# A change to a kernel

A Trainium2 kernel in Tile. Each change is traced through the code before it is run; then its result is given, and at the end why.

## The inputs

From the reference program:

~~~python
D_MODEL = 1024
BATCH = 1
SEQ = 1024
DEPTH = 2
N_MIXERS = 2
N_ATTN_LAYERS = (DEPTH + 1) // 2
N_HGRN_LAYERS = DEPTH // 2
ATT_HEADS = 16
ATT_HEAD_DIM = 64
ATT_KV_HEADS = 2
Q_LORA_RANK = 256
IDX_HEADS = 8
IDX_DIM = 128
INDEX_TOPK = 256
Q_BLOCK = 128
ATT_KV_DIM = ATT_KV_HEADS * ATT_HEAD_DIM
ATT_IN_DIM = Q_LORA_RANK + 2 * ATT_KV_DIM + IDX_DIM + IDX_HEADS
HGRN_EXPAND = 128
HGRN_HEADS = D_MODEL // HGRN_EXPAND
HGRN_F_DIM = HGRN_HEADS * HGRN_EXPAND
HGRN_V_DIM = D_MODEL // HGRN_HEADS
HGRN_CHUNK = 64
HGRN_IN_DIM = 2 * HGRN_F_DIM + D_MODEL + D_MODEL
D_FF = -(-8 * D_MODEL // (3 * 256)) * 256
ROPE_THETA = 500000.0
ATT_ROT_DIM = ATT_HEAD_DIM // 4
IDX_ROT_DIM = IDX_DIM // 4
DEEPNORM_ALPHA = (2 * DEPTH) ** 0.25
DEEPNORM_BETA = (8 * DEPTH) ** -0.25
LN_EPS = 1e-5
RMS_EPS = 1e-6
kernel_name = "dsa_hgrn2_interleaved_deepnorm"
~~~

The reference program's inputs, by name, type and shape:

~~~text
x: float32 [1, 1024, 1024]
positions: int32 [1, 1024]
att_w_in: float32 [1, 1024, 648]
att_g_cq: float32 [1, 256]
att_w_uq: float32 [1, 256, 1024]
att_w_iq: float32 [1, 256, 1024]
att_g_ik: float32 [1, 128]
att_b_ik: float32 [1, 128]
att_w_o: float32 [1, 1024, 1024]
hgrn_lb_logits: float32 [2, 1024]
hgrn_w_in: float32 [1, 1024, 4096]
hgrn_g_norm: float32 [1, 128]
hgrn_w_o: float32 [1, 1024, 1024]
ffn_w_gate: float32 [2, 1024, 2816]
ffn_w_up: float32 [2, 1024, 2816]
ffn_w_down: float32 [2, 2816, 1024]
ln_g: float32 [2, 2, 1024]
ln_b: float32 [2, 2, 1024]
~~~

## The kernel

This version passes the check below. Parts that the changes do not touch are left out, as marked.

~~~python
import math
from contextlib import ExitStack, contextmanager
import numpy as np
import concourse.bass as bass
from concourse import mybir
F32 = mybir.dt.float32
F32R = mybir.dt.float32r
BF16 = mybir.dt.bfloat16
F16 = mybir.dt.float16
I32 = mybir.dt.int32
U8 = mybir.dt.uint8
U16 = mybir.dt.uint16
AF = mybir.ActivationFunctionType
ALU = mybir.AluOpType
PSUM = bass.MemoryType.PSUM
P = 128
T = 1024
D = 1024
NT = T // P
KD = D // P
DFF = 2816
NFF = DFF // P
ALPHA = 4.0**0.25
LN_EPS = 1e-5
RMS_EPS = 1e-6
# ... lines 26 to 30 left out
    rest = decimal.Decimal("0.159154943091895335768883763372514362034459645740456448747667")
    parts = []
    for _ in range(4):
        e = math.floor(math.log2(float(rest)))
        scale = decimal.Decimal(2) ** (11 - e)
# ... lines 36 to 40 left out
class Core:
# ... lines 42 to 44 left out
        self.small = pools["small"]
        self.big = self.wa = self.gbp = None
        self.ident = ident
        self.resid = None
        self.n = 0
    @contextmanager
    def psum(self):
        tc = self.tc
        with (
            tc.tile_pool(name=self.name("psA"), bufs=4, space=PSUM, reuse_waits="tile") as self.psA,
            tc.tile_pool(name=self.name("psB"), bufs=2, space=PSUM, reuse_waits="tile") as self.psB,
            tc.tile_pool(name=self.name("psC"), bufs=2, space=PSUM, reuse_waits="tile") as self.psC,
        ):
            yield
    def name(self, s):
        self.n += 1
        return f"{s}_{self.n}"
    def tile(self, pool, shape, dt, tag, **kw):
        return pool.tile(shape, dt, tag=tag, name=self.name(tag), **kw)
    def ps_a(self):
        return [self.tile(self.psA, [P, 512], F32, "A") for _ in range(2)]
    def ps_b(self):
# ... lines 67 to 78 stand in the diff
        mm(out, a[0], b[1], start=False, stop=False)
        mm(out, a[1], b[0], start=False, stop=last)
    def rsqrt(self, x, n, scale, eps, tag):
        nc, v = self.nc, self.nc.vector
        h = self.tile(self.small, [P, n], F32, tag + "h")
        y = self.tile(self.small, [P, n], F32, tag + "y")
        t = self.tile(self.small, [P, n], F32, tag + "t")
        v.tensor_scalar(h, x, scale, eps, op0=ALU.mult, op1=ALU.add)
        v.tensor_scalar(y.bitcast(I32), h.bitcast(I32), -0.5, 1597463007.0, op0=ALU.mult, op1=ALU.add)
        for _ in range(3):
            v.tensor_tensor(t, y, y, op=ALU.mult)
            v.scalar_tensor_tensor(t, t, -0.5, h, op0=ALU.mult, op1=ALU.mult)
            v.scalar_tensor_tensor(y, t, 1.5, y, op0=ALU.add, op1=ALU.mult)
        return y
    def layer_norm(self, ts, g, b, engs=None):
# ... lines 94 to 96 left out
        for i, t in enumerate(ts):
            r = self.resid[:, t, :]
            st = self.tile(self.small, [P, 2, 6], F32, "lnst")
            for c in range(2):
                v.bn_stats(st[:, c, :], r[:, c * 512 : (c + 1) * 512])
            v.bn_aggr(mv[:, i, :], st.rearrange("p a b -> p (a b)"))
        rs = self.rsqrt(mv[:, :, 1], n, 1.0, LN_EPS, f"ln{n}")
        mr = self.tile(self.small, [P, n], F32, f"lnmr{n}")
        v.scalar_tensor_tensor(mr, mv[:, :, 0], -1.0, rs, op0=ALU.mult, op1=ALU.mult)
        for i, t in enumerate(ts):
            r = self.resid[:, t, :]
# ... lines 108 to 133 stand in the diff
            for c in range(2):
                ps = self.ps_c() if c or tail is not None else self.ps_b()
                for i, (h, w) in enumerate(parts):
                    ht = tuple(x[:, (off + n) * P : (off + n + 1) * P] for x in h)
                    wt = tuple(x[:, c * 512 : (c + 1) * 512] for x in w)
                    self.mm3(ps, ht, wt, i == 0, i == len(parts) - 1)
                r = self.resid[:, t, c * 512 : (c + 1) * 512]
                if first:
                    v.scalar_tensor_tensor(r, r, ALPHA, ps, op0=ALU.mult, op1=ALU.add)
                else:
                    v.tensor_tensor(r, r, ps, op=ALU.add)
            if tail is not None:
                tail(t)
    def row(self):
        return self.tile(self.gbp, [P, D], F32, "gb", bufs=2)
    def load_gb(self, g, b):
        gb = [self.row() for _ in range(2)]
# ... lines 151 to 355 stand in the diff
        self.nc.sync.dma_start(pt, pos)
        self.nc.sync.dma_start(it, inv.partition_broadcast(P))
        return pt, it
    def rope_tables(self, cp, wp, pt, it):
        nc, v = self.nc, self.nc.vector
        n = NT * 16
        pf = self.tile(wp, [P, NT], F32, "posf")
# ... lines 363 to 398 left out
    def rope(self, eng, pool, tag, x, half, cos, sin):
        nh = x.shape[1]
        shape = [P, nh, 2, half]
        xv = x.rearrange("p n (j h) -> p n j h", j=2)
# ... lines 403 to 405 left out
        eng.tensor_tensor(tmp, xv, bc(sin), op=ALU.mult)
        eng.tensor_tensor(xv, xv, bc(cos), op=ALU.mult)
        eng.tensor_tensor(xv[:, :, 0, :], xv[:, :, 0, :], tmp[:, :, 1, :], op=ALU.subtract)
        eng.tensor_tensor(xv[:, :, 1, :], xv[:, :, 1, :], tmp[:, :, 0, :], op=ALU.add)
    def split(self, hi, lo, x):
        self.nc.scalar.copy(hi, x)
        self.nc.vector.tensor_tensor(lo, x, hi.bitcast(F32), op=ALU.subtract)
    ORDER = (3, 4, 5, 2, 1, 7, 6)
    def raw(self, shape):
# ... lines 415 to 434 stand in the diff
        how = {1: (b11, b22, ALU.add), 2: b11, 3: (b12, b22, ALU.subtract), 4: (b21, b11, ALU.subtract), 5: b22,
               6: (b11, b12, ALU.add), 7: (b21, b22, ALU.add)}
        hi, lo = self.parts(self.xp, [P, 4, 256], n, "x")
        src = how[n]
        eng = gp if n in (4, 2, 7) else v
        if not isinstance(src, tuple):
            nc.scalar.copy(hi, src)
            eng.tensor_tensor(lo, src, hi.bitcast(F32), op=ALU.subtract)
        elif n in (6, 7):
            dst = b12 if n == 6 else b21
            v.tensor_tensor(dst, src[0], src[1], op=src[2])
            nc.scalar.copy(hi, dst)
            eng.tensor_tensor(lo, dst, hi.bitcast(F32), op=ALU.subtract)
        else:
            for i in range(2):
                sl = slice(2 * i, 2 * i + 2)
                x = self.raw([P, 2, 256])
                v.tensor_tensor(x, src[0][:, sl, :], src[1][:, sl, :], op=src[2])
# ... lines 453 to 462 stand in the diff
        how = {1: (a11, a22, ALU.add), 2: (a21, a22, ALU.add), 3: a11, 4: a22, 5: (a11, a12, ALU.add),
               6: (a21, a11, ALU.subtract), 7: (a12, a22, ALU.subtract)}
        hi, lo = self.parts(self.wp, [P, 512], n, "w")
# ... lines 466 to 581 stand in the diff
        with (
            tc.tile_pool(name="kv", bufs=1, side="right") as kvp,
            tc.tile_pool(name="qd", bufs=1, space=bass.MemoryType.DRAM) as qd,
        ):
            s = self.att = type("Att", (), {})()
            s.a = a
# ... lines 588 to 597 left out
            with (
                tc.tile_pool(name="cs", bufs=1) as csp,
                tc.tile_pool(name="at", bufs=1, reuse_waits="tile") as tp,
# ... lines 601 to 604 left out
            rp = ctx.enter_context(tc.tile_pool(name="res", bufs=1, reuse_waits="tile"))
            self.resid = self.tile(rp, [P, NT, D], F32, "resid")
            self.gbp = ctx.enter_context(tc.tile_pool(name="gb", bufs=1, reuse_waits="tile"))
            with (
                tc.tile_pool(name="wo", bufs=1, reuse_waits="tile") as self.big,
                tc.tile_pool(name="bt", bufs=1, reuse_waits="tile") as bp,
                tc.tile_pool(name="psL", bufs=2, space=PSUM, reuse_waits="tile") as s.psL,
                tc.tile_pool(name="psI", bufs=1, space=PSUM, reuse_waits="tile") as s.psI,
                tc.tile_pool(name="psT", bufs=2, space=PSUM, reuse_waits="tile") as s.psT,
                tc.tile_pool(name="psO", bufs=2, space=PSUM, reuse_waits="tile") as s.psO,
                tc.tile_pool(name="psW", bufs=1, space=PSUM, reuse_waits="tile") as s.psW,
# ... lines 616 to 621 left out
        nc, v, gp, s = self.nc, self.nc.vector, self.nc.gpsimd, self.att
        a = s.a
        IN = 648
        xs, xin = {}, {}
# ... lines 626 to 629 left out
        pos, inv = self.rope_load(tp, a["pos"], a["inv"])
        wq, wk = [
            [tuple(self.tile(ap, [P, 1024], F32R, f"{n}{c}{k}") for c in "hl") for k in range(2)]
# ... lines 633 to 636 left out
        slots = [(tp, "qx", 2)] * 2 + [(s.sel, f"sc{i}", 1) for i in (3, 2, 1, 0)]
        def raw(i, n):
            pool, tag, bufs = slots[i % len(slots)]
            return self.tile(pool, [P, n], F32, tag, bufs=bufs)
# ... lines 641 to 644 left out
        gcq = self.tile(ap, [P, 256], F32, "gcq")
        gik = self.tile(ap, [P, P], F32, "gik")
        bik = self.tile(ap, [P, P], F32, "bik")
        for d, n in ((gcq, "gcq"), (gik, "gik"), (bik, "bik")):
            nc.sync.dma_start(d, a[n].partition_broadcast(P))
        def part(h, l, r, eng=gp):
# ... lines 651 to 694 left out
            sq = self.tile(tp, [P, 2], F32, "sq", bufs=2)
# ... lines 696 to 705 left out
            kk = self.tile(tp, [P, 2, 2, 2, 64], F32, "kk")
# ... lines 707 to 798 left out
        S = (j + 1) * P
        return (1, S) if S <= 512 else (2, S // 2)
    def index(self, j):
        nc, v, gp, s = self.nc, self.nc.vector, self.nc.gpsimd, self.att
        bp = s.sel
        nch, n = self.chunks(j)
        S = nch * n
        sc = self.tile(bp, [P, S], F32, f"sc{j % 4}")
        def load(k):
            raw = self.tile(bp, [P, P], F32, "itr", bufs=2)
            nc.sync.dma_start(raw, s.ids[j][:, k, :])
            it = [self.tile(bp, [P, P], F32R, f"it{i}", bufs=3) for i in range(2)]
            nc.scalar.copy(it[0], raw)
            gp.tensor_tensor(it[1], raw, it[0].bitcast(F32), op=ALU.subtract)
            return it
# ... lines 814 to 846 left out
        nc, v, gp, s = self.nc, self.nc.vector, self.nc.gpsimd, self.att
# ... lines 848 to 881 left out
        hi = cand.bitcast(F32)
# ... lines 883 to 922 left out
        self.norms = []
        nc, v, gp, s = self.nc, self.nc.vector, self.nc.gpsimd, self.att
        wo, gb = [], []
        oh, ol = [[self.tile(self.big, [P, 4, T], F32R, f"{n}{i}") for i in range(2)] for n in ("xh", "xl")]
        def load(k):
            nc.sync.dma_start(self.resid[:, k, :], s.a["w_o"][k])
# ... lines 929 to 941 left out
        s.idx_ps = lambda: self.tile(s.psI, [P, 512], F32, "I")
# ... lines 943 to 980 left out
        raw = self.tile(bp, [P, 4, P], F32, "qr", bufs=2)
# ... lines 982 to 992 left out
        S = nch * n
        hh = gi * 8 + h
# ... lines 995 to 1008 left out
        nc.scalar.activation(p, p, AF.Exp, bias=nm, scale=-1.0, accum_out=sm[:, h : h + 1])
        for s0 in range(0, j + 1, 4):
            m = min(4, j + 1 - s0)
            pt = self.tile(s.psT, [P, 512], F32, "T")
# ... lines 1013 to 1026 left out
    def heads_out(self, bp, gi, po, sm, oth, otl):
# ... lines 1028 to 1036 left out
        of = o.rearrange("p h d -> p (h d)")
        pt = self.tile(self.att.psO, [P, 512], F32, "O").rearrange("p (k c) -> p k c", k=4)
# ... lines 1039 to 1041 left out
    def att_out(self, j, o, wo, gb):
        for c in range(2):
            pw = self.tile(self.att.psW, [P, 512], F32, "W")
            for k in range(KD):
                ws = tuple(w[:, c * 512 : (c + 1) * 512] for w in wo[k])
                self.mm3(pw, (o[0][:, k, :], o[1][:, k, :]), ws, k == 0, k == KD - 1)
                if k % 2:
                    yield
            r = self.resid[:, j, c * 512 : (c + 1) * 512]
            self.nc.vector.scalar_tensor_tensor(r, r, ALPHA, pw, op0=ALU.mult, op1=ALU.add)
# ... lines 1052 to 1058 stand in the diff
        tc.tile_pool(name="const", bufs=1) as cp,
        tc.tile_pool(name="small", bufs=2) as small,
        ExitStack() as ctx,
    ):
        idt = cp.tile([P, P], F32, name="ident")
        nc.sync.dma_start(idt, ident)
        c = Core(tc, dict(small=small), idt)
        a = dict(pos=pos, inv=inv, gcq=gcq, gik=gik, bik=bik, w_in=w_in, w_uq=w_uq, w_iq=w_iq, w_o=w_o)
# ... lines 1067 to 1078 stand in the diff
             "0x1.fa8b84p-14", "0x1.be2188p-15", "0x1.88ec22p-16", "0x1.5a0f4ep-17", "0x1.30c94ep-18"]
def _layout(inputs):
    i = {k: np.asarray(v) for k, v in inputs.items()}
    def cols(w, n):
        lead = w.shape[:-2]
        w = w.reshape(*lead, KD, P, -1, n)
        m = len(lead)
# ... lines 1086 to 1096 stand in the diff
        x=i["x"][0],
        ident=np.eye(P, dtype=np.float32),
        lvl=lvl,
        inv=np.array([float.fromhex(f) for f in _INV_FREQ], np.float32),
        pos=i["positions"].reshape(NT, P).T,
        gcq=i["att_g_cq"][0],
        gik=i["att_g_ik"][0],
        bik=i["att_b_ik"][0],
        w_in=i["att_w_in"][0].reshape(KD, P, -1),
        w_uq=i["att_w_uq"][0].reshape(2, P, D),
# ... lines 1107 to 1116 stand in the diff
        lnb=i["ln_b"],
    )
def kernel(**inputs):
    import numpy as _np
    import concourse.bacc as _bacc
    import concourse.tile as _tile
# ... lines 1123 to 1127 left out
    for name in _ARGS:
        a = _np.ascontiguousarray(laid[name])
        arrays[f"in_{name}_dram"] = a
        args.append(nc.dram_tensor(f"in_{name}_dram", a.shape, _mybir.dt.from_np(a.dtype), kind="ExternalInput").ap())
    for i, (shape, dtype) in enumerate(_OUTS):
        dt = _mybir.dt.from_np(_np.dtype(dtype))
        args.append(nc.dram_tensor(f"out_{i}_dram", shape, dt, kind="ExternalOutput").ap())
# ... lines 1135 to 1140 left out
~~~

## The check

Each version is built for the chip and then run in the instruction-level simulator with its race detector on. The run must end, and the outputs must be finite and agree with the reference within bounds. A version can fail by a data race, a semaphore race, a deadlock, NaN or inf, wrong values, a read of memory that it has not written, or a refusal by the build. The simulator fills memory that was never written with NaN and refuses most reads of bytes that still belong to an earlier tile. Tile gives a tile its slot at its first write; tiles of one tag take their slots in the order in which the code first writes them, while other ready work may be reordered; a deadlock over slots is found when the kernel is built.

## Change 1, to the kernel above

~~~diff
--- before.py
+++ after.py
@@ -67,12 +67,6 @@
         return self.tile(self.psB, [P, 512], F32, "B")
     def ps_c(self):
         return self.tile(self.psC, [P, 512], F32, "C")
-    def alloc_xT(self):
-        self.xh, self.xl = zip(
-            *([self.tile(self.big, [P, 4, T], F32R, f"x{c}{i}") for c in "hl"] for i in range(2))
-        )
-    def xt(self, k, lo, hi):
-        return self.xh[k // 4][:, k % 4, lo:hi], self.xl[k // 4][:, k % 4, lo:hi]
     def mm3(self, out, a, b, first, last):
         mm = self.nc.tensor.matmul
         mm(out, a[0], b[0], start=first, stop=False)
@@ -108,26 +102,15 @@
             self.nc.scalar.activation(r, r, AF.Identity, bias=mr[:, i : i + 1], scale=rs[:, i : i + 1])
             (engs[i] if engs else self.nc.gpsimd).tensor_tensor(r, r, g, op=ALU.mult)
             v.tensor_tensor(r, r, b, op=ALU.add)
-    def transpose_x(self, t):
-        for i in range(2):
-            ps = self.ps_b().rearrange("p (k c) -> p k c", k=4)
-            for k in range(4):
-                c = (4 * i + k) * P
-                self.nc.tensor.transpose(ps[:, k, :], self.resid[:, t, c : c + P], self.ident)
-            hi = self.xh[i][:, :, t * P : (t + 1) * P]
-            lo = self.xl[i][:, :, t * P : (t + 1) * P]
-            self.nc.scalar.copy(hi, ps)
-            self.nc.vector.tensor_tensor(lo, ps, hi.bitcast(F32), op=ALU.subtract)
-    def weight(self, pool, src, tag, raw, kt=None, eng=None):
+    def weight(self, parts, src, raw, eng=None):
         nc = self.nc
-        hi = self.tile(pool, [P, 1024], F32R, tag + "h")
-        lo = self.tile(pool, [P, 1024], F32R, tag + "l")
-        nc.sync.dma_start(raw, src)
-        nc.scalar.copy(hi, raw)
-        (eng or nc.gpsimd).tensor_tensor(lo, raw, hi.bitcast(F32), op=ALU.subtract)
-        if kt is None:
-            return hi, lo
-        return tuple(w.rearrange("p (a b) -> p a b", a=kt) for w in (hi, lo))
+        n = D // len(raw)
+        for i, x in enumerate(raw):
+            sl = slice(i * n, (i + 1) * n)
+            nc.sync.dma_start(x, src[:, sl])
+            nc.scalar.copy(parts[0][:, sl], x)
+            (eng or nc.gpsimd).tensor_tensor(parts[1][:, sl], x, parts[0][:, sl].bitcast(F32), op=ALU.subtract)
+        return parts
     def down(self, parts, tiles, first, tail, off=0):
         v = self.nc.vector
         for n, t in enumerate(tiles):
@@ -151,205 +134,6 @@
         for d, src in zip(gb, (g, b)):
             self.nc.sync.dma_start(d, src.partition_broadcast(P))
         return gb
-    def proj(self, out, w, lo, hi):
-        for k in range(KD):
-            self.mm3(out, (w[0][:, k, :], w[1][:, k, :]), self.xt(k, lo, hi), k == 0, k == KD - 1)
-    def hgrn(self, lbl, wqf, wig, wo, gn, lvl, g, b, norms):
-        nc, tc, v = self.nc, self.tc, self.nc.vector
-        HB = 512
-        NB = HB // P
-        with ExitStack() as ctx:
-            def pool(name, bufs=1):
-                return ctx.enter_context(tc.tile_pool(name=name, bufs=bufs, reuse_waits="tile"))
-            self.big, self.wa = pool("xT"), pool("wa", 4)
-            vps, hps, ops = [pool("hgv0")], [pool("hgh0")], [pool("hgo1")]
-            vps.append(pool("hgv1"))
-            hps.append(pool("hgh1"))
-            ops = [pool("hgo0")] + ops + [pool("hgo2")]
-            cp, dp, rp = pool("hgc"), pool("hgd"), pool("hgr")
-            NH = 8
-            self.alloc_xT()
-            for t in range(NT - len(norms)):
-                self.transpose_x(t)
-            lt = self.tile(cp, [P, 2, NH], F32, "lbl")
-            nc.sync.dma_start(lt, lbl)
-            gnt = self.tile(cp, [P, P], F32, "gnorm")
-            nc.sync.dma_start(gnt, gn.partition_broadcast(P))
-            lv = self.tile(cp, [P, 8, P], U8, "lvl")
-            lvi = self.tile(dp, [P, 8, P], I32, "dh")
-            nc.sync.dma_start(lvi, lvl)
-            v.tensor_copy(lv, lvi)
-            m = self.tile(cp, [P, NH], F32, "lbm")
-            v.tensor_tensor(m, lt[:, 0, :], lt[:, 1, :], op=ALU.max)
-            for i in range(2):
-                v.tensor_tensor(lt[:, i, :], lt[:, i, :], m, op=ALU.subtract)
-            nc.scalar.activation(lt, lt, AF.Exp)
-            v.tensor_tensor(m, lt[:, 0, :], lt[:, 1, :], op=ALU.add)
-            v.reciprocal(m, m)
-            for i in range(2):
-                v.tensor_tensor(lt[:, i, :], lt[:, i, :], m, op=ALU.mult)
-            lb = self.tile(cp, [P, NH], F32, "lb")
-            v.tensor_tensor(lb, lt[:, 0, :], lt[:, 1, :], op=ALU.add)
-            v.tensor_tensor(lb, lb, lt[:, 0, :], op=ALU.subtract)
-            oml = self.tile(cp, [P, NH], F32, "oml")
-            v.tensor_scalar(oml, lb, -1.0, 1.0, op0=ALU.mult, op1=ALU.add)
-            gb = None
-            todo = []
-            heads = {}
-            def load(h):
-                raw = self.row
-                if h == 0:
-                    slots = iter([self.tile(vp, [P, D], F32, tag) for vp in vps for tag in ("vt", "gs")])
-                    raw = lambda: next(slots)
-                qf = [self.weight(self.wa, wqf[i, h], "w", raw(), KD) for i in range(2)]
-                ig = [self.weight(self.wa, wig[h, i], "w", raw(), 4) for i in range(2)]
-                vt, gs = (self.tile(vps[h % 2], [P, NT, P], F32, tag) for tag in ("vt", "gs"))
-                heads[h] = qf, ig, vt, gs
-            def project(h, s):
-                if s == 0:
-                    load(h)
-                ps = self.ps_a()
-                for y, w in zip(ps, heads[h][0]):
-                    self.proj(y, w, s * HB, (s + 1) * HB)
-                return ps
-            def gates(h, s):
-                _, ig, vt, gs = heads[h]
-                ps = [y.rearrange("p (t j c) -> p t j c", t=2, j=2) for y in self.ps_a()]
-                for i in range(NB):
-                    t = NB * s + i
-                    for k in range(KD):
-                        w = ig[k // 4]
-                        self.mm3(
-                            ps[i // 2][:, i % 2],
-                            self.xt(k, t * P, (t + 1) * P),
-                            (w[0][:, k % 4, :], w[1][:, k % 4, :]),
-                            k == 0,
-                            k == KD - 1,
-                        )
-                for i, y in enumerate(ps):
-                    sl = slice(NB * s + 2 * i, NB * s + 2 * i + 2)
-                    nc.scalar.copy(vt[:, sl, :], y[:, :, 0, :])
-                    nc.scalar.activation(gs[:, sl, :], y[:, :, 1, :], AF.Sigmoid)
-                    v.tensor_tensor(gs[:, sl, :], gs[:, sl, :], y[:, :, 1, :], op=ALU.mult)
-                    gn2 = gnt.rearrange("p (o c) -> p o c", o=1).to_broadcast([P, 2, P])
-                    nc.gpsimd.tensor_tensor(gs[:, sl, :], gs[:, sl, :], gn2, op=ALU.mult)
-            S = None
-            ps = project(0, 0)
-            for h, s in [(h, s) for h in range(NH) for s in range(2)]:
-                _, _, vt, gs = heads[h]
-                if s == 0:
-                    S = None
-                early = bool(norms)
-                if early:
-                    gates(h, s)
-                    for n in range(len(norms), 0, -1):
-                        norms.pop(0)()
-                        self.transpose_x(NT - n)
-                if todo:
-                    self.down(*todo.pop())
-                if s == 0:
-                    dw = self.weight(dp, wo[h], "d", self.row())
-                q, pf, kk, sf = (self.tile(hps[s], [P, HB], F32, tag) for tag in ("q", "pf", "k", "sf"))
-                nc.scalar.activation(q, ps[0], AF.Sigmoid)
-                v.tensor_tensor(q, q, ps[0], op=ALU.mult)
-                nc.scalar.activation(pf, ps[1], AF.Sigmoid)
-                v.tensor_scalar(pf, pf, oml[:, h : h + 1], lb[:, h : h + 1], op0=ALU.mult, op1=ALU.add)
-                v.tensor_scalar(kk, pf, -1.0, 1.0, op0=ALU.mult, op1=ALU.add)
-                nc.gpsimd.memset(sf, 1.0)
-                at = self.tile(rp, [P, NB, P], F32, "at", bufs=2)
-                def scores(a, c, lev):
-                    pl = self.ps_b().rearrange("p (t c) -> p t c", t=NB)
-                    H = (1 << lev) // 2
-                    rows, cols = slice(0, P - H), slice(H, P)
-                    for n in range(NB):
-                        m = n * P
-                        lhs, rhs = a[:, m : m + P - H], c[:, m + H : m + P]
-                        nc.tensor.matmul(pl[rows, n, cols], lhs, rhs, start=True, stop=True)
-                    o = (rows, slice(0, NB), cols)
-                    mask = lv[rows, lev : lev + 1, cols].to_broadcast([P - H, NB, P - H])
-                    if lev == 0:
-                        v.tensor_tensor(at, pl, mask, op=ALU.mult)
-                    elif lev == 7:
-                        v.tensor_copy(at[o], pl[o])
-                    else:
-                        v.copy_predicated(at[o], mask, pl[o])
-                scores(kk, q, 0)
-                for lev in range(1, 8):
-                    H = 1 << (lev - 1)
-                    view = lambda x: x.rearrange("p (n j h) -> p n j h", j=2, h=H)
-                    x = self.tile(rp, [P, HB], F32, "x", bufs=2)
-                    xv, kv, qv, pv, sv = (view(y) for y in (x, kk, q, pf, sf))
-                    nb = HB // (2 * H)
-                    if lev == 1:
-                        nc.scalar.copy(xv[:, :, 0, :], kv[:, :, 0, :])
-                    else:
-                        v.tensor_tensor(xv[:, :, 0, :], kv[:, :, 0, :], sv[:, :, 0, :], op=ALU.mult)
-                    v.tensor_tensor(xv[:, :, 1, :], qv[:, :, 1, :], pv[:, :, 1, :], op=ALU.mult)
-                    scores(x, x, lev)
-                    ends = [pv[:, :, j, H - 1 : H].to_broadcast([P, nb, H]) for j in range(2)]
-                    if lev == 1:
-                        nc.scalar.copy(sv[:, :, 0, :], pv[:, :, 1, :])
-                    else:
-                        v.tensor_tensor(sv[:, :, 0, :], sv[:, :, 0, :], ends[1], op=ALU.mult)
-                    v.tensor_tensor(pv[:, :, 1, :], pv[:, :, 1, :], ends[0], op=ALU.mult)
-                v.tensor_tensor(kk, kk, sf, op=ALU.mult)
-                v.tensor_tensor(q, q, pf, op=ALU.mult)
-                if (h, s) != (NH - 1, 1):
-                    ps = project(h + s, 1 - s)
-                if not early:
-                    gates(h, s)
-                pk = self.ps_c().rearrange("p (t c) -> p t c", t=NB)
-                for n in range(NB):
-                    nc.tensor.transpose(pk[:, n, :], kk[:, n * P : (n + 1) * P], self.ident)
-                kt = self.tile(rp, [P, NB, P], F32, "kt")
-                nc.scalar.copy(kt, pk)
-                pd = self.ps_c().rearrange("p (t c) -> p t c", t=NB)
-                for n in range(NB):
-                    nc.tensor.matmul(pd[:, n, :], kt[:, n, :], vt[:, s * NB + n, :], start=True, stop=True)
-                st = self.tile(rp, [P, NB, P], F32, "st", bufs=2)
-                states = [S] + [st[:, n, :] for n in range(NB)]
-                for n in range(NB):
-                    if states[n] is None:
-                        v.tensor_copy(states[n + 1], pd[:, n, :])
-                    else:
-                        e = pf[:, (n + 1) * P - 1 : (n + 1) * P]
-                        v.scalar_tensor_tensor(
-                            states[n + 1], states[n], e, pd[:, n, :], op0=ALU.mult, op1=ALU.add
-                        )
-                S = states[NB]
-                po = self.ps_c().rearrange("p (t c) -> p t c", t=NB)
-                sq = self.tile(self.small, [P, NB], F32, "rmq")
-                for n in range(NB):
-                    nc.tensor.matmul(
-                        po[:, n, :], at[:, n, :], vt[:, s * NB + n, :], start=True, stop=states[n] is None
-                    )
-                    if states[n] is not None:
-                        nc.tensor.matmul(
-                            po[:, n, :], q[:, n * P : (n + 1) * P], states[n], start=False, stop=True
-                        )
-                for n in range(NB):
-                    nc.scalar.activation(
-                        kk[:, n * P : (n + 1) * P], po[:, n, :], AF.Square, accum_out=sq[:, n : n + 1]
-                    )
-                on = self.tile(rp, [P, NB, P], F32, "on")
-                v.tensor_tensor(on, po, gs[:, s * NB : (s + 1) * NB, :], op=ALU.mult)
-                rs = self.rsqrt(sq, NB, 1.0 / P, RMS_EPS, "rm")
-                for n in range(NB):
-                    nc.scalar.activation(on[:, n, :], on[:, n, :], AF.Copy, scale=rs[:, n : n + 1])
-                pt = self.ps_c()
-                for n in range(NB):
-                    nc.tensor.transpose(pt[:, n * P : (n + 1) * P], on[:, n, :], self.ident)
-                oh, ol = (self.tile(ops[(2 * h + s) % 3], [P, HB], F32R, tag) for tag in ("oh", "ol"))
-                self.split(oh, ol, pt)
-                last = None
-                if h == NH - 1:
-                    if gb is None:
-                        gb = self.load_gb(g, b)
-                    norm = lambda t: self.layer_norm([t], *gb)
-                    last = (lambda t: norms.append(lambda: norm(t))) if s else norm
-                todo.append(([((oh, ol), dw)], range(s * NB, (s + 1) * NB), h == 0, last))
-            self.down(*todo.pop())
-        return norms
     def rope_load(self, wp, pos, inv):
         pt = self.tile(wp, [P, NT], I32, "pos")
         it = self.tile(wp, [P, 16], F32, "inv")
@@ -415,20 +199,20 @@
         return self.tile(self.fp, shape, F32, "raw", bufs=2)
     def parts(self, pool, shape, n, tag):
         return tuple(self.tile(pool, shape, F32R, f"{tag}{c}{n}") for c in "hl")
-    def blocks(self, s):
+    def slot(self, n, shape=(P, D), dt=F32):
+        return self.tile(self.fp, list(shape), dt, f"f{n // 2}{n % 2}")
+    def blocks(self, s, ps):
         nc = self.nc
-        self.f = f = [[self.tile(self.fp, [P, 4, 256], F32, f"f{i}{j}") for j in range(2)] for i in range(2)]
+        self.f = f = [[self.slot(2 * i + j, (P, 4, 256)) for j in range(2)] for i in range(2)]
         for c in range(2):
             for j in range(2):
                 t = 4 * s + 2 * j + c
-                ps2 = [self.ps_b(), self.ps_b()] if s else self.ps_a()
                 for i in range(2):
-                    ps = ps2[i].rearrange("p (k c) -> p k c", k=4)
+                    y = ps().rearrange("p (k c) -> p k c", k=4)
                     for k in range(4):
                         o = (4 * i + k) * P
-                        nc.tensor.transpose(ps[:, k, :], self.resid[:, t, o : o + P], self.ident)
-                    dst = f[i][j][:, :, c * P : (c + 1) * P]
-                    nc.scalar.copy(dst, ps)
+                        nc.tensor.transpose(y[:, k, :], self.resid[:, t, o : o + P], self.ident)
+                    nc.scalar.copy(f[i][j][:, :, c * P : (c + 1) * P], y)
     def tokens(self, n):
         nc, v, gp = self.nc, self.nc.vector, self.nc.gpsimd
         (b11, b12), (b21, b22) = self.f
@@ -453,10 +237,12 @@
                 nc.scalar.copy(hi[:, sl, :], x)
                 eng.tensor_tensor(lo[:, sl, :], x, hi[:, sl, :].bitcast(F32), op=ALU.subtract)
         return hi, lo
-    def ffn_load(self, wgu, f):
-        w = self.tile(self.gup, [P, 2, 2, 512], F32, "wgu", bufs=2)
-        self.nc.sync.dma_start(w.rearrange("p a b c -> p (a b c)"), wgu[f])
-        return w
+    def load_unit(self):
+        if self.queue:
+            w = self.tile(self.gup, [P, 2, 2, 512], F32, "wgu", bufs=2)
+            s, src = self.queue.pop(0)
+            self.nc.sync.dma_start(w.rearrange("p a b c -> p (a b c)"), src)
+            self.raws.append((s, w))
     def weights(self, w, ops, n):
         nc, v, gp = self.nc, self.nc.vector, self.nc.gpsimd
         a11, a12, a21, a22 = (w[:, i, j, :] for i in range(2) for j in range(2))
@@ -466,116 +252,282 @@
         src = how[n]
         if isinstance(src, tuple):
             raw = self.raw([P, 512])
-            v.tensor_tensor(raw, src[0], src[1], op=src[2])
+            (gp if n in self.pool_sums else v).tensor_tensor(raw, src[0], src[1], op=src[2])
             src = raw
         nc.scalar.copy(hi, src)
-        (v if n == 6 else gp).tensor_tensor(lo, src, hi.bitcast(F32), op=ALU.subtract)
+        (v if n in self.vector_lows else gp).tensor_tensor(lo, src, hi.bitcast(F32), op=ALU.subtract)
         ops[n] = tuple(x.rearrange("p (k c) -> p k c", k=4) for x in (hi, lo))
     def product(self, out, n, ops):
         for k in range(4):
             self.mm3(out, tuple(x[:, k, :] for x in ops[n]), tuple(x[:, k, :] for x in self.xs[n]), k == 0, k == 3)
-    def unit(self, ops, nxt):
-        nc, v, gp = self.nc, self.nc.vector, self.nc.gpsimd
+    def unit(self, pq, r, use=None):
+        nc, v = self.nc, self.nc.vector
+        cur, ops, xs = self.ops, {}, self.xs
+        s = self.raws.pop(0)[0]
+        more = self.raws
+        if more and more[0][0] != s:
+            xs = {}
         def pair(a, b):
             ps = self.tile(self.psA, [P, 2, 256], F32, "A")
             for i, n in enumerate((a, b)):
                 if n:
-                    self.product(ps[:, i, :], n, ops)
+                    self.product(ps[:, i, :], n, cur)
             return ps
-        def t(tag):
-            return self.tile(self.wp, [P, 2, 256], F32, tag)
+        def nxt(*ns):
+            for n in ns:
+                if more:
+                    self.weights(more[0][1], ops, n)
+                    if n not in xs:
+                        xs[n] = self.tokens(n)
         m34 = pair(3, 4)
-        c = t("c34")
+        c = self.tile(self.wp, [P, 2, 256], F32, "c34")
         nc.scalar.copy(c, m34)
-        nxt(3)
-        nxt(4)
+        nxt(3, 4)
         m52 = pair(5, 2)
-        r, pq = t("r"), t("pq")
         v.tensor_tensor(r, c, m52, op=ALU.add)
         v.tensor_tensor(pq[:, 0, :], c[:, 1, :], m52[:, 0, :], op=ALU.subtract)
         v.tensor_tensor(pq[:, 1, :], c[:, 0, :], m52[:, 1, :], op=ALU.subtract)
-        nxt(5)
-        nxt(2)
+        nxt(5, 2)
         m1 = pair(1, None)
         v.tensor_tensor(pq, pq, m1[:, 0:1, :].to_broadcast([P, 2, 256]), op=ALU.add)
         nxt(1)
         m76 = pair(7, 6)
         v.tensor_tensor(pq, pq, m76, op=ALU.add)
-        sg = c
-        nc.scalar.activation(sg[:, 0, :], pq[:, 0, :], AF.Silu)
-        nc.scalar.activation(sg[:, 1, :], r[:, 0, :], AF.Silu)
-        v.tensor_tensor(sg[:, 0, :], sg[:, 0, :], r[:, 1, :], op=ALU.mult)
-        v.tensor_tensor(sg[:, 1, :], sg[:, 1, :], pq[:, 1, :], op=ALU.mult)
-        nxt(7)
-        nxt(6)
-        sg = sg.rearrange("p a b -> p (a b)")
-        hh = self.tile(self.wp, [P, 512], F32R, "hh", bufs=4)
-        hl = self.tile(self.wp, [P, 512], F32R, "hl", bufs=4)
-        nc.scalar.copy(hh, sg)
-        v.tensor_tensor(hl, sg, hh.bitcast(F32), op=ALU.subtract)
-        return hh, hl
-    def ffn(self, wgu, wd, g, b, order, before=(), tail=None):
+        if use:
+            use(c)
+        nxt(7, 6)
+        self.ops, self.xs = ops, xs
+        self.load_unit()
+    @contextmanager
+    def dense(self, wgu, hw):
+        self.queue = [(s, w[f]) for w in (wgu[0], hw, wgu[1]) for s in range(2) for f in range(w.shape[0])]
+        self.raws, self.ops, self.xs, self.todo = [], {}, {}, []
+        self.pool_sums, self.vector_lows = (), (6,)
         with ExitStack() as ctx:
-            for n in order:
-                pool = self.tc.tile_pool(name=self.name(n), bufs=3 if n == "dp" else 1, reuse_waits="tile")
-                setattr(self, n, ctx.enter_context(pool))
-            return self.ffn_halves(wgu, wd, g, b, before, tail)
-    def ffn_halves(self, wgu, wd, g, b, before, tail):
-        seq = [(s, f) for s in range(2) for f in range(NFF)]
-        raws = [self.ffn_load(wgu, f) for _, f in seq[:2]]
-        ops = {}
-        gb = None
-        todo, pend, norms = [], [], list(before)
-        def norm(ts, engs=None):
-            self.layer_norm(ts, *gb, engs)
+            for n in ("xp", "wp", "fp", "gup"):
+                setattr(self, n, ctx.enter_context(self.tc.tile_pool(name=n, bufs=1, reuse_waits="tile")))
+            self.load_unit()
+            self.load_unit()
+            self.blocks(0, lambda: self.tile(self.psA, [P, 512], F32, "A"))
+            for n in self.ORDER:
+                self.weights(self.raws[0][1], self.ops, n)
+                self.xs[n] = self.tokens(n)
+            yield
+    def later(self, ts, g, b, tail=None):
+        gb = self.load_gb(g, b)
+        def norm(t):
+            self.layer_norm([t], *gb)
             if tail is not None:
-                for t in ts:
-                    tail(t)
-        def later(t):
-            norms.append(lambda: norm([t]))
+                tail(t)
+        self.norms.extend(lambda t=t: norm(t) for t in ts)
+    def ffn(self, wd, g, b, tail=None):
+        with self.tc.tile_pool(name=self.name("ff"), bufs=1, reuse_waits="tile") as pool:
+            for s in range(2):
+                self.ffn_half(pool, s, wd, g, b, tail)
+    def ffn_half(self, pool, s, wd, g, b, tail):
+        nc, v, todo = self.nc, self.nc.vector, self.todo
+        pend = []
+        gb = []
         def last(t):
             if t % 2:
-                norm([t - 1, t], (self.nc.vector, self.nc.gpsimd))
-        for u, (s, f) in enumerate(seq):
-            if u == 0:
-                self.blocks(0)
-                self.xs = {}
-                for n in self.ORDER:
-                    self.weights(raws[0], ops, n)
-                    self.xs[n] = self.tokens(n)
-            if (s, f) == (0, NFF - 2):
-                self.blocks(1)
-            cur, ops = ops, {}
-            more = u + 1 < len(seq)
-            xs = self.xs if (s, f) != (0, NFF - 1) else {}
-            def nxt(n, ops=ops):
-                if more:
-                    self.weights(raws[1], ops, n)
-                    if n not in xs:
-                        xs[n] = self.tokens(n)
-            raw = self.row() if (s, f) in seq[NFF - 2 : NFF] else self.tile(self.fp, [P, D], F32, f"f{f % 2}0")
-            dw = self.weight(self.dp, wd[f], "d", raw, eng=self.nc.vector)
-            h = self.unit(cur, nxt)
-            self.xs = xs
-            raws.pop(0)
-            if u + 2 < len(seq):
-                raws.append(self.ffn_load(wgu, seq[u + 2][1]))
+                self.layer_norm([t - 1, t], *gb, (nc.vector, nc.gpsimd))
+                tail(t - 1)
+                tail(t)
+        end = last if s and tail is not None else None
+        for f in range(NFF):
+            final = f == NFF - 1
+            if f == NFF - 2 and end is None:
+                self.blocks(1 - s, self.ps_b)
+            raw = self.row() if f >= NFF - 2 and end is None else self.slot(f % 2 * 2)
+            dw = tuple(self.tile(pool, [P, D], F32R, tag, bufs=3) for tag in ("dh", "dl"))
+            self.weight(dw, wd[f], [raw], nc.vector)
+            pq, r = (self.tile(pool, [P, 2, 256], F32, tag) for tag in ("pq", "r"))
+            h = tuple(self.tile(pool, [P, 512], F32R, tag, bufs=4) for tag in ("hh", "hl"))
+            def use(sg):
+                nc.scalar.activation(sg[:, 0, :], pq[:, 0, :], AF.Silu)
+                nc.scalar.activation(sg[:, 1, :], r[:, 0, :], AF.Silu)
+                v.tensor_tensor(sg[:, 0, :], sg[:, 0, :], r[:, 1, :], op=ALU.mult)
+                v.tensor_tensor(sg[:, 1, :], sg[:, 1, :], pq[:, 1, :], op=ALU.mult)
+                self.act = sg.rearrange("p a b -> p (a b)")
+            self.unit(pq, r, use)
+            self.split(*h, self.act)
             if todo:
                 self.down(*todo.pop(0))
-            if norms and f > 0:
-                norms.pop(0)()
+            if self.norms and f > 0:
+                self.norms.pop(0)()
             pend.append((h, dw))
             if f % 2:
-                if f == NFF - 1 and gb is None:
-                    gb = self.load_gb(g, b)
-                end = (last if s and tail is not None else later) if f == NFF - 1 else None
+                if final and end is not None:
+                    gb.extend(self.load_gb(g, b))
                 for i in range(2):
-                    todo.append((pend, range(4 * s + 2 * i, 4 * s + 2 * i + 2), f == 1, end, 2 * i))
+                    tiles = range(4 * s + 2 * i, 4 * s + 2 * i + 2)
+                    todo.append((pend, tiles, f == 1, end if final else None, 2 * i))
                 pend = []
-            if f == NFF - 1:
+            if final:
                 while todo:
                     self.down(*todo.pop(0))
-        return norms
+        if end is None:
+            self.later(range(4 * s, 4 * s + 4), g, b, tail)
+    def hgrn(self, lbl, wo, gn, lvl, g, b):
+        with self.tc.tile_pool(name="hg", bufs=1, reuse_waits="tile") as pool:
+            self.hg = pool
+            self.hgrn_consts(pool, lbl, gn, lvl)
+            for s in range(2):
+                self.hgrn_half(s, wo, g, b)
+    def hgrn_consts(self, pool, lbl, gn, lvl):
+        nc, v, gp = self.nc, self.nc.vector, self.nc.gpsimd
+        NH = 8
+        self.qf = self.gates(pool, "qf")
+        lt = self.tile(pool, [P, 2, NH], F32, "lbl")
+        nc.sync.dma_start(lt, lbl)
+        self.gnc = self.tile(pool, [P, 1], F32, "gnorm")
+        nc.sync.dma_start(self.gnc, gn)
+        self.lv = self.tile(pool, [P, 8, P], U8, "lvl")
+        lvi = self.slot(1, [P, 8, P], I32)
+        nc.sync.dma_start(lvi, lvl)
+        gp.tensor_copy(self.lv, lvi)
+        m = self.tile(pool, [P, NH], F32, "lbm")
+        v.tensor_tensor(m, lt[:, 0, :], lt[:, 1, :], op=ALU.max)
+        for i in range(2):
+            v.tensor_tensor(lt[:, i, :], lt[:, i, :], m, op=ALU.subtract)
+        nc.scalar.activation(lt, lt, AF.Exp)
+        v.tensor_tensor(m, lt[:, 0, :], lt[:, 1, :], op=ALU.add)
+        v.reciprocal(m, m)
+        for i in range(2):
+            v.tensor_tensor(lt[:, i, :], lt[:, i, :], m, op=ALU.mult)
+        self.lb = self.tile(pool, [P, NH], F32, "lb")
+        v.tensor_tensor(self.lb, lt[:, 0, :], lt[:, 1, :], op=ALU.add)
+        v.tensor_tensor(self.lb, self.lb, lt[:, 0, :], op=ALU.subtract)
+        self.oml = self.tile(pool, [P, NH], F32, "oml")
+        v.tensor_scalar(self.oml, self.lb, -1.0, 1.0, op0=ALU.mult, op1=ALU.add)
+        self.S = self.tile(pool, [P, NH, P], F32, "S")
+    def gates(self, pool, tag):
+        x = self.tile(pool, [P, 4, 256], F32, tag)
+        self.unit(x[:, 0::3, :], x[:, 1:3, :])
+        return x.rearrange("p (a b) c -> p a (b c)", a=2)
+    def hgrn_half(self, s, wo, g, b):
+        nc, v, gp, pool, todo, lv = self.nc, self.nc.vector, self.nc.gpsimd, self.hg, self.todo, self.lv
+        HB = 512
+        NB = HB // P
+        NH = 8
+        for h in range(NH):
+            if todo:
+                self.down(*todo.pop(0))
+            if self.norms and h > 0:
+                self.norms.pop(0)()
+            if h < NH - 1:
+                dw = self.weight((self.slot(2, dt=F32R), self.slot(3, dt=F32R)), wo[h], [self.slot(h % 2)])
+            else:
+                dw = tuple(self.tile(self.gbp, [P, D], F32R, "gb", bufs=2) for _ in range(2))
+                self.weight(dw, wo[h], [self.raw([P, 512]) for _ in range(2)])
+                self.blocks(1 - s, self.ps_c)
+            q, pf = self.qf[:, 0, :], self.qf[:, 1, :]
+            def new():
+                return tuple(self.tile(pool, [P, HB], F32, tag, bufs=3) for tag in ("k", "qd"))
+            kk, qd = new()
+            nc.scalar.activation(kk, q, AF.Sigmoid)
+            v.tensor_tensor(q, q, kk, op=ALU.mult)
+            nc.scalar.activation(pf, pf, AF.Sigmoid)
+            v.tensor_scalar(pf, pf, self.oml[:, h : h + 1], self.lb[:, h : h + 1], op0=ALU.mult, op1=ALU.add)
+            v.tensor_scalar(kk, pf, -1.0, 1.0, op0=ALU.mult, op1=ALU.add)
+            v.tensor_tensor(qd, q, pf, op=ALU.mult)
+            at = self.tile(pool, [P, NB, P], F32, "at")
+            pairs = lambda x: x.rearrange("p t (n j) -> p t n j", j=2)
+            for i in range(2):
+                y = self.tile(pool, [P, 2, 192], F32, "y")
+                qv, fv = (pairs(x.rearrange("p (t c) -> p t c", c=P)[:, 2 * i : 2 * i + 2]) for x in (q, qd))
+                yv = pairs(y[:, :, :P])
+                nc.scalar.copy(yv[:, :, :, 0], qv[:, :, :, 0])
+                nc.scalar.copy(y[:, :, P:], qv[:, :, :, 1])
+                nc.scalar.copy(yv[:, :, :, 1], fv[:, :, :, 1])
+                pl = self.ps_b()[:, :384].rearrange("p (t c) -> p t c", t=2)
+                for n in range(2):
+                    m = (2 * i + n) * P
+                    nc.tensor.matmul(pl[:, n, :], kk[:, m : m + P], y[:, n, :], start=True, stop=True)
+                o = at[:, 2 * i : 2 * i + 2, :]
+                v.tensor_tensor(o, pl[:, :, :P], lv[:, 0:1, :].to_broadcast([P, 2, P]), op=ALU.mult)
+                mask = lv[:, 1:2, :64].to_broadcast([P, 2, 64])
+                v.copy_predicated(pairs(o)[:, :, :, 1], mask, pl[:, :, P:])
+            tot, rest = pf, self.tile(pool, [P, HB], F32, "tt")
+            for lev in range(1, 8):
+                H = 1 << (lev - 1)
+                if lev > 1:
+                    pl = self.ps_b().rearrange("p (t c) -> p t c", t=NB)
+                    rows, cols = slice(0, P - H), slice(H, P)
+                    for n in range(NB):
+                        m = n * P
+                        lhs, rhs = kk[:, m : m + P - H], qd[:, m + H : m + P]
+                        nc.tensor.matmul(pl[rows, n, cols], lhs, rhs, start=True, stop=True)
+                    o = (rows, slice(0, NB), cols)
+                    if lev == 7:
+                        v.tensor_copy(at[o], pl[o])
+                    else:
+                        mask = lv[rows, lev : lev + 1, cols].to_broadcast([P - H, NB, P - H])
+                        v.copy_predicated(at[o], mask, pl[o])
+                nb = HB // (2 * H)
+                ends = tot.rearrange("p (n j) -> p n j", j=2)
+                ke, qe = (ends[:, :, j : j + 1].to_broadcast([P, nb, H]) for j in (1, 0))
+                old = kk, qd
+                kk, qd = new()
+                kv, qv, ko, qo = (x.rearrange("p (n j h) -> p n j h", j=2, h=H) for x in (kk, qd, *old))
+                v.tensor_tensor(kv[:, :, 0, :], ko[:, :, 0, :], ke, op=ALU.mult)
+                v.tensor_tensor(qv[:, :, 1, :], qo[:, :, 1, :], qe, op=ALU.mult)
+                nc.scalar.copy(kv[:, :, 1, :], ko[:, :, 1, :])
+                nc.scalar.copy(qv[:, :, 0, :], qo[:, :, 0, :])
+                tot, rest = rest[:, :nb], rest[:, nb:]
+                gp.tensor_tensor(tot, ends[:, :, 0], ends[:, :, 1], op=ALU.mult)
+            if h < NH - 1:
+                self.qf = self.gates(pool, "qf")
+            vg = self.gates(pool, "vg")
+            gs = vg[:, 1, :]
+            sg = self.tile(self.wp, [P, HB], F32, "c34")
+            nc.scalar.activation(sg, gs, AF.Sigmoid)
+            gp.tensor_tensor(gs, gs, sg, op=ALU.mult)
+            if h == NH - 1 and s == 0:
+                self.qf = self.gates(pool, "qf")
+            pv = self.ps_c().rearrange("p (t c) -> p t c", t=NB)
+            for n in range(NB):
+                nc.tensor.transpose(pv[:, n, :], vg[:, 0, n * P : (n + 1) * P], self.ident)
+            vt = self.tile(pool, [P, NB, P], F32, "vt")
+            nc.scalar.copy(vt, pv)
+            NS = NB - s
+            pk = self.ps_c().rearrange("p (t c) -> p t c", t=NB)
+            for n in range(NS):
+                nc.tensor.transpose(pk[:, n, :], kk[:, n * P : (n + 1) * P], self.ident)
+            kt = self.tile(pool, [P, NB, P], F32, "kt")
+            nc.scalar.copy(kt[:, :NS, :], pk[:, :NS, :])
+            pd = self.ps_c().rearrange("p (t c) -> p t c", t=NB)
+            for n in range(NS):
+                nc.tensor.matmul(pd[:, n, :], kt[:, n, :], vt[:, n, :], start=True, stop=True)
+            st = self.tile(pool, [P, NB - 1, P], F32, "st")
+            states = [self.S[:, h, :] if s else None] + [st[:, n, :] for n in range(NB - 1)] + [self.S[:, h, :]]
+            for n in range(NS):
+                if states[n] is None:
+                    v.tensor_copy(states[n + 1], pd[:, n, :])
+                else:
+                    e = tot[:, n : n + 1]
+                    v.scalar_tensor_tensor(states[n + 1], states[n], e, pd[:, n, :], op0=ALU.mult, op1=ALU.add)
+            po = self.ps_c().rearrange("p (t c) -> p t c", t=NB)
+            sq = self.tile(self.small, [P, NB], F32, "rmq")
+            for n in range(NB):
+                nc.tensor.matmul(po[:, n, :], at[:, n, :], vt[:, n, :], start=True, stop=states[n] is None)
+                if states[n] is not None:
+                    nc.tensor.matmul(po[:, n, :], qd[:, n * P : (n + 1) * P], states[n], start=False, stop=True)
+            for n in range(NB):
+                nc.scalar.activation(vt[:, n, :], po[:, n, :], AF.Square, accum_out=sq[:, n : n + 1])
+            rs = self.rsqrt(sq, NB, 1.0 / P, RMS_EPS, "rm")
+            on = self.tile(pool, [P, NB, P], F32, "kt")
+            for n in range(NB):
+                nc.scalar.activation(on[:, n, :], po[:, n, :], AF.Copy, scale=rs[:, n : n + 1])
+            pt = self.ps_c()
+            for n in range(NB):
+                nc.tensor.transpose(pt[:, n * P : (n + 1) * P], on[:, n, :], self.ident)
+            v.scalar_tensor_tensor(gs, pt, self.gnc, gs, op0=ALU.mult, op1=ALU.mult)
+            oh, ol = (self.tile(pool, [P, HB], F32R, tag) for tag in ("oh", "ol"))
+            self.split(oh, ol, gs)
+            todo.append(([((oh, ol), dw)], range(s * NB, (s + 1) * NB), h == 0, None))
+        self.down(*todo.pop(0))
+        self.later(range(s * NB, (s + 1) * NB), g, b)
     def attention(self, ctx, a, x, g, b):
         nc, tc, v = self.nc, self.tc, self.nc.vector
         NH, IH = 16, 8
@@ -1052,7 +1004,7 @@
         self.norms.append(lambda: self.layer_norm([j], *gb))
         if j < NT - 1:
             self.norms.pop()()
-def kernel_body(tc, x, ident, lvl, inv, pos, gcq, gik, bik, w_in, w_uq, w_iq, w_o, lbl, wqf, wig, hwo, gn,
+def kernel_body(tc, x, ident, lvl, inv, pos, gcq, gik, bik, w_in, w_uq, w_iq, w_o, lbl, hw, hwo, gn,
                       wgu, wd, lng, lnb, out):
     nc = tc.nc
     with (
@@ -1067,12 +1019,11 @@
         c.attention(ctx, a, x, lng[0, 0], lnb[0, 0])
         def store(t):
             nc.sync.dma_start(out[t * P : (t + 1) * P, :], c.resid[:, t, :])
-        with c.psum():
-            norms = c.ffn(wgu[0], wd[0], lng[0, 1], lnb[0, 1], ("xp", "dp", "wp", "fp", "gup"), before=c.norms)
-            norms = c.hgrn(lbl, wqf, wig, hwo, gn, lvl, lng[1, 0], lnb[1, 0], norms)
-            c.ffn(wgu[1], wd[1], lng[1, 1], lnb[1, 1], ("xp", "gup", "fp", "wp", "dp"), norms, tail=store)
-_ARGS = ["x", "ident", "lvl", "inv", "pos", "gcq", "gik", "bik", "w_in", "w_uq", "w_iq", "w_o", "lbl", "wqf", "wig",
-         "hwo", "gn", "wgu", "wd", "lng", "lnb"]
+        with c.psum(), c.dense(wgu, hw):
+            c.ffn(wd[0], lng[0, 1], lnb[0, 1])
+            c.hgrn(lbl, hwo, gn, lvl, lng[1, 0], lnb[1, 0])
+            c.ffn(wd[1], lng[1, 1], lnb[1, 1], tail=store)
+_ARGS = ["x", "ident", "lvl", "inv", "pos", "gcq", "gik", "bik", "w_in", "w_uq", "w_iq", "w_o", "lbl", "hw", "hwo", "gn", "wgu", "wd", "lng", "lnb"]
 _OUTS = [((1, T, D), "float32")]
 _INV_FREQ = ["0x1p+0", "0x1.c2ef76p-2", "0x1.8d275ep-3", "0x1.5dc95ap-4", "0x1.341190p-5", "0x1.0f5386p-6",
              "0x1.ddee9cp-8", "0x1.a4ee40p-9", "0x1.72ba44p-10", "0x1.46831ap-11", "0x1.1f91f0p-12",
@@ -1086,11 +1037,13 @@
         w = w.transpose(*range(m), m + 2, m + 1, m, m + 3)
         return w.reshape(*lead, -1, P, KD * n)
     hw = i["hgrn_w_in"][0]
-    ig = hw[:, 2 * D :].reshape(2, 4, P, 2, D // P, P).transpose(4, 0, 2, 1, 3, 5).reshape(D // P, 2, P, 1024)
+    qf, ig = (np.concatenate([cols(w, P) for w in np.split(m, 2, 1)], 2) for m in np.split(hw, 2, 1))
+    order = [qf[0]] + [w for h in range(D // P - 1) for w in (qf[h + 1], ig[h])] + [ig[D // P - 1]]
     s, t = np.arange(P)[:, None], np.arange(P)[None, :]
     lvl = np.zeros((P, 8, P), np.int32)
-    lvl[:, 0] = s == t
-    for n in range(1, 8):
+    lvl[:, 0] = (s % 2 == 0) & (t // 2 == s // 2)
+    lvl[:, 1] = 2 * t + 1 == s
+    for n in range(2, 8):
         h = 1 << (n - 1)
         lvl[:, n] = (s // (2 * h) == t // (2 * h)) & (s // h % 2 == 0) & (t // h % 2 == 1)
     return dict(
@@ -1107,10 +1060,9 @@
         w_iq=i["att_w_iq"][0].reshape(2, P, D),
         w_o=i["att_w_o"][0].reshape(KD, P, D),
         lbl=i["hgrn_lb_logits"].reshape(2, D // P, P).transpose(2, 0, 1),
-        wqf=np.stack([cols(hw[:, :D], P), cols(hw[:, D : 2 * D], P)]),
-        wig=ig,
+        hw=np.stack(order),
         hwo=i["hgrn_w_o"][0].reshape(D // P, P, D),
-        gn=i["hgrn_g_norm"][0],
+        gn=i["hgrn_g_norm"][0][:, None],
         wgu=np.concatenate([cols(i["ffn_w_gate"], P), cols(i["ffn_w_up"], P)], 3),
         wd=i["ffn_w_down"].reshape(2, NFF, P, D),
         lng=i["ln_g"],
~~~

### Trace

1. The diff, hunk by hunk.
   - `alloc_xT`, `xt`, `transpose_x` and `proj` go; `weight` now fills given `parts` from a list of raw tiles.
   - The old `hgrn` goes.
   - `slot` names the fp tags f00 to f11, and `blocks` takes a PSUM allocator.
   - `load_unit` replaces `ffn_load`, with a queue over wgu[0], hw and wgu[1].
   - `unit` writes caller-given `pq` and `r`. `dense`, `later` and `ffn_half` drive it.
   - The new `hgrn_half` uses pool hg, PSUM tags A, B and C, and masks lvl 0 to 6.
   - Host layout: `hw` is [16,128,2048], `gn` is [128,1], lvl[:,0] and lvl[:,1] change.

2. Does the queue order match the consumers? `order` is qf0, qf1, ig0, qf2, ig1, ..., qf7, ig6, ig7: 1+14+1 = 16 units. `hgrn_consts` takes qf0. Head 0 calls `gates("qf")` (qf1) and then `gates("vg")` (ig0). Head 6 takes qf7 and ig6; head 7 takes ig7 and, for s=0, the qf0 of the second half. For s=1 head 7 takes only ig7, so 16 per half holds. Each FFN half takes 22 units. Two units are preloaded and each `unit` pops one and loads one, so `more[0]` is always the next unit; at the end `if more` guards.

3. Are the token operands right at each half change? `if more and more[0][0] != s: xs = {}` makes the last unit of a half rebuild tokens from `self.f`. The flags go 0,1,0,1,0,1, so each change is seen. `blocks` runs before: at f=20 in FFN halves, at h=7 in hgrn.
   Its resid rows must be normalised. FFN half 0 leaves norms for tiles 0 to 3, popped at f=1..4 of half 1, before f=20 calls `blocks(0)`. Half 1 leaves tiles 4 to 7, popped at h=1..4, before h=7 calls `blocks(1)`. Hgrn half 0 leaves tiles 0 to 3, popped at h=1..4 of s=1, before its h=7. Layer 1 half 0 pops tiles 4 to 7 at f=1..4. The attention norm of tile 7 pops at f=1.

4. Can `down` scale a row before its norm? At h=1, `down` for head 0 runs ahead of `self.norms.pop(0)()`. For s=0 it touches tiles 0 to 3 while the pending norms are for 4 to 7; for s=1 the reverse. The FFN halves alternate likewise. Closed.

5. Slots of tags f00 to f11, one buffer each. Heads 0 to 6 put `dw` in f10 and f11 as F32R, raw in f00 or f01. Head h+1 first issues `self.down(*todo.pop(0))`, the last reader of the old `dw`. At h=7 the `dw` moves to the two gb buffers and raw to two [P,512] `raw` tiles, so `blocks` may take all four f slots. The gb pair is free, since its norms ended by h=4, and `later` loads new gb rows only after the final `down`. In FFN halves where `end` is None, f=20 and 21 use `row()` on the same grounds. No cycle appears.
   The triple-buffered dh/dl needs a fourth buffer at f=3 while the second `down` of pair 0,1 follows in code order. Neither `unit(3)` nor that `down` reads dw(3), so ready work can go ahead of the waiting load, and no cycle closes.

6. The layout of `gates`: `unit(x[:, 0::3, :], x[:, 1:3, :])` gives pq rows 0 and 3, r rows 1 and 2. The FFN use pairs silu(pq0) with r1 and silu(r0) with pq1, so rows 0,1 are the first matrix for both token blocks and rows 2,3 the second. Rearranging to a=2 gives q then f, or v then g. All four rows are written before the view is read.

7. Level-0 scores. y has even columns q, odd columns q·f, then 64 odd q columns: 192 wide, two make 384 fp32, 1536 bytes, within a 2 KiB bank. Mask 0 is s even with t in the same pair: s=t even, and s=t-1 decayed by f_t. Mask 1, `2 * t + 1 == s`, sets the odd diagonal from the last 64 columns. The first multiply writes every byte of `at`, so no NaN stays under `copy_predicated`.

8. The decay loop. At lev 1, H=1, nb=256: even k gains f of the odd partner, odd qd gains f of the even one. At lev 2 the product uses k decayed to the pair's end and qd from its start; mask 2 picks s//2 even, t//2 odd within four. At lev 7, H=64, nb=4, rows 0..63 and cols 64..127 are copied whole. `rest` consumes 256+128+64+32+16+8+4 = 508 of 512. Then `tot` has four columns, the chunk decays that `e = tot[:, n : n + 1]` needs. Three k/qd buffers cover old and new.

9. State. s=0: NS=4, chunk states go to st0..2 and `self.S[:, h]`. s=1: starts from S, NS=3, output reads states 0 to 3. kt is written and read only for NS. The Trainium skill's PSUM page says a start clears the bank's bits: each `po[:, n]` group finishes before the next start, so earlier data stays and nothing loses an accumulation.

10. Does `gnc` scale the right axis? `pt` is feature-major after the transpose, so a [P,1] scalar is per feature. `scalar_tensor_tensor(gs, pt, self.gnc, gs)` has one PSUM tensor input, within the PSUM page's limit. The gpsimd operands gs, sg, ends, lvi and lv are all in SBUF. qf is rewritten only after the last reads of q and pf. Tag kt serves `on` after pd has read kt.

11. Space. Before: xp 56 + dp 24 + wp 50 + fp 20 + gup 16 = 166 KiB beside resid 32 and gb 8. After, FFN: 56 + wp 30 + 20 + 16 + ff 44 = 166 KiB, in bytes 169984 both times. The hg pool is qf 4, vg 4, lvl 1, S 4, k and qd 12, at 2, y 1.5, tt 2, vt 2, kt 2, st 1.5, oh and ol 4: 40 KiB plus under half a KiB of small tiles, below ff's 44. PSUM stays 4+2+2 banks.

12. Callers of the old `weight` or `xt` in left-out attention lines cannot be seen; the verdict does not rest on them. No fault was met. The riskiest new access is the reuse of f00 to f11 for `dw` and `blocks` at h=7, closed by the earlier `self.down(*todo.pop(0))` and the move of `dw` to gb. The forecast is a pass.

Verdict before the run: it passes the check (chance of passing: 77 in 100).

### Result

The version passed the check.

## Why change 1 passed

A near version deadlocked:

~~~text
DeadlockException: Deadlock detected!
Tile f00_2899_11880 (needed by I-11883, InstDMACopy from kernel.py::110) is waiting for a slot of tag 'f00' of pool 'fp' (bufs=1); all of that tag's slots are held by f00_2785_11346.
Tile f10_2931_12031 (needed by I-12034, InstDMACopy from kernel.py::110) is waiting for a slot of tag 'f10' of pool 'fp' (bufs=1); all of that tag's slots are held by f10_2787_11348.
Tile xh5_3696_15854 (needed by I-15856, InstTensorCopy from kernel.py::225) is waiting for a slot of tag 'xh5' of pool 'xp' (bufs=1); all of that tag's slots are held by xh5_2858_11680.
[cut]
~~~

From that version to this one:

~~~diff
--- before.py
+++ after.py
@@ -314,8 +314,11 @@
                 self.xs[n] = self.tokens(n)
             yield
-    def later(self, ts, g, b):
+    def later(self, ts, g, b, tail=None):
         gb = self.load_gb(g, b)
-        for t in ts:
-            self.norms.append(lambda t=t: self.layer_norm([t], *gb))
+        def norm(t):
+            self.layer_norm([t], *gb)
+            if tail is not None:
+                tail(t)
+        self.norms.extend(lambda t=t: norm(t) for t in ts)
     def ffn(self, wd, g, b, tail=None):
         with self.tc.tile_pool(name=self.name("ff"), bufs=1, reuse_waits="tile") as pool:
@@ -334,5 +337,5 @@
         for f in range(NFF):
             final = f == NFF - 1
-            if f == NFF - 2 and end is None and s==0:
+            if f == NFF - 2 and end is None:
                 self.blocks(1 - s, self.ps_b)
             raw = self.row() if f >= NFF - 2 and end is None else self.slot(f % 2 * 2)
@@ -365,5 +368,5 @@
                     self.down(*todo.pop(0))
         if end is None:
-            self.later(range(4 * s, 4 * s + 4), g, b)
+            self.later(range(4 * s, 4 * s + 4), g, b, tail)
     def hgrn(self, lbl, wo, gn, lvl, g, b):
         with self.tc.tile_pool(name="hg", bufs=1, reuse_waits="tile") as pool:
@@ -1019,6 +1022,6 @@
         with c.psum(), c.dense(wgu, hw):
             c.ffn(wd[0], lng[0, 1], lnb[0, 1])
-            while c.norms: c.norms.pop(0)()
-            [store(t) for t in range(8)]
+            c.hgrn(lbl, hwo, gn, lvl, lng[1, 0], lnb[1, 0])
+            c.ffn(wd[1], lng[1, 1], lnb[1, 1], tail=store)
 _ARGS = ["x", "ident", "lvl", "inv", "pos", "gcq", "gik", "bik", "w_in", "w_uq", "w_iq", "w_o", "lbl", "hw", "hwo", "gn", "wgu", "wd", "lng", "lnb"]
 _OUTS = [((1, T, D), "float32")]
~~~

The easiest place to break is the half change. In the last unit of a half, `if more and more[0][0] != s:` sets `xs = {}`, so `tokens` rebuilds from `self.f`. Those tiles have tags f00 to f11 with one buffer each, and `self.slot(f % 2 * 2)` uses f00 and f10 for the down weights. `if f == NFF - 2 and end is None:` calls `self.blocks(1 - s, self.ps_b)` first, so `self.f` names new tiles and the old ones end with the previous half's rebuild.

The near version added `and s==0`. In half 1 of the first FFN `blocks` is skipped, yet `hw` follows in the queue with flag 0, so the last unit's `tokens` reads the tiles that half 0's `blocks(1)` wrote. These stay live through half 1, while its first raws need their slots.

The message agrees: f00_2899 and f10_2931 wait in a DMA copy (likely `weight`) on f00_2785 and f10_2787, whose name numbers fit one `blocks` call. The new xh5 likely waits on the xh5 that half 1's blocked products still read. The rule, that a slot frees only after its tile's last access, fits the message and the code. This was found at build, so nothing reaches a chip.

The trace in hindsight. The forecast was right. Step 3 decided it: the rebuild comes from `self.f`, and `blocks` runs before it at f=20 or h=7, the call whose absence deadlocked the near version. Step 1 misstates one thing: `unit` is called by `ffn_half` and `gates`, while `dense` sets up the queue and first operands and `later` queues norms. The counts stand on a recount: 16 units per hgrn half, 508 of 512 columns of `rest`, 169984 bytes before and after, 40 KiB plus small tiles in hg, 8 PSUM banks. Step 12 named the reuse of f00 to f11 for `dw` and `blocks` at h=7 as riskiest; the run points instead to the FFN half change. The pass bears out step 5's finding that the fourth dh/dl buffer at f=3 closes no cycle, and settles, for the build and simulator, step 12's doubt over callers in left-out lines.

To carry over. When single-buffered tiles kept on the object are refilled per half and their slots also serve as scratch, check that every half change refills them before the rebuild reads them; a skipped refill keeps the old tiles live across the scratch writes.
